# A change to a kernel

A Trainium2 kernel in Tile. Each change is traced through the code before it is run; then its result is given, and at the end why.

## The inputs

From the reference program:

~~~python
D_MODEL = 1024
BATCH = 1
SEQ = 512
DEPTH = 2
HEAD_DIM = 64
Q_BLOCK = 128
MIX_W = 512
N_BRANCH = 4
SWA_HEADS = 8
SWA_KV_HEADS = 2
SWA_WINDOW = 128
CONV_K = 3
NSA_HEADS = 8
NSA_KV_HEADS = 2
CMP_BLOCK = 32
CMP_STRIDE = 16
CMP_HIDDEN = 256
SEL_BLOCK = 64
SEL_TOPK = 16
NSA_WINDOW = 512
RET_HEADS = 4
RET_QK_DIM = 64
RET_V_DIM = 128
RET_CHUNK = 128
ROPE_BASE = 10000.0
D_FF = 2816
EPS = 1e-6
SWA_Q = SWA_HEADS * HEAD_DIM
SWA_KV = SWA_KV_HEADS * HEAD_DIM
NSA_Q = NSA_HEADS * HEAD_DIM
NSA_KV = NSA_KV_HEADS * HEAD_DIM
RET_QK = RET_HEADS * RET_QK_DIM
RET_V = RET_HEADS * RET_V_DIM
IN_WIDTHS = (
    SWA_Q, SWA_KV, SWA_KV,
    MIX_W, MIX_W, MIX_W,
    NSA_Q, NSA_KV, NSA_KV, NSA_KV, NSA_KV, NSA_KV, NSA_KV,
    NSA_HEADS * 3,
    RET_QK, RET_QK, RET_V, RET_V,
    N_BRANCH * D_MODEL,
)
IN_TOTAL = sum(IN_WIDTHS)
SPLIT_POINTS = tuple(int(v) for v in np.cumsum(IN_WIDTHS)[:-1])
kernel_name = "hybrid_parallel_gated_swa_conv_nsa_retention"
~~~

The reference program's inputs, by name, type and shape:

~~~text
x: float32 [1, 512, 1024]
ffn1_norm: float32 [2, 1024]
ffn1_w_gate: float32 [2, 1024, 2816]
ffn1_w_up: float32 [2, 1024, 2816]
ffn1_w_down: float32 [2, 2816, 1024]
mix_norm: float32 [2, 1024]
w_in: float32 [2, 1024, 9240]
merge_gate_bias: float32 [2, 4096]
swa_q_gain: float32 [2, 64]
swa_k_gain: float32 [2, 64]
swa_sinks: float32 [2, 8]
conv_w: float32 [2, 3, 1, 512]
nsa_q_gain: float32 [2, 64]
nsa_k_gain: float32 [2, 3, 64]
cmp_pos_k: float32 [2, 32, 64]
cmp_pos_v: float32 [2, 32, 64]
cmp_wk1: float32 [2, 2048, 256]
cmp_wk2: float32 [2, 256, 64]
cmp_wv1: float32 [2, 2048, 256]
cmp_wv2: float32 [2, 256, 64]
ret_norm_gain: float32 [2, 512]
w_branch: float32 [2, 4, 512, 1024]
w_out: float32 [2, 1024, 1024]
ffn2_norm: float32 [2, 1024]
ffn2_w_gate: float32 [2, 1024, 2816]
ffn2_w_up: float32 [2, 1024, 2816]
ffn2_w_down: float32 [2, 2816, 1024]
~~~

## The kernel

This version passes the check below. Parts that the changes do not touch are left out, as marked.

~~~python
import math
from contextlib import ExitStack
import numpy as np
import concourse.bass as bass
import concourse.tile as tile
from concourse import mybir
F32 = mybir.dt.float32
F32R = mybir.dt.float32r
I32 = mybir.dt.int32
AF = mybir.ActivationFunctionType
OP = mybir.AluOpType
AX = mybir.AxisListType
T = 512
D = 1024
NT = T // 128
KT = D // 128
# ... lines 17 to 28 left out
_CW = dict(ident=128, causal=512, band=256, cmpm=NT * 32, xi=RH, zeta=RH, decay=2, half=32, empty=NT,
           dmask=RH * 128, cos=NT * 32, sin=NT * 32)
_CM = sum(_CW[k] for k in ("causal", "band", "cmpm", "xi", "zeta", "decay", "half", "empty"))
def _consts():
# ... lines 33 to 48 left out
    half = 32
    inv = f(10000.0) ** (-np.arange(half, dtype=f) / f(half))
    ang = (np.arange(T, dtype=f)[:, None] * inv[None, :]).astype(f)
    for nm, v in (("cos", np.cos(ang)), ("sin", np.sin(ang))):
        c[nm] = v.reshape(NT, 128, half).transpose(1, 0, 2).reshape(128, -1)
# ... lines 54 to 58 left out
    c["half"] = np.pad(np.stack([p < 64, p >= 64], 1), ((0, 0), (0, 30)))
    return np.ascontiguousarray(np.concatenate([c[k].astype(f) for k in _CW], 1))
def body(tc, ins, out):
    nc = tc.nc
    pe, dve, act, pool, sp = nc.tensor, nc.vector, nc.scalar, nc.gpsimd, nc.sync
    L = ins["w_in"].shape[0]
    es = ExitStack()
    cp = es.enter_context(tc.tile_pool(name="cp", bufs=1))
    wp = es.enter_context(tc.tile_pool(name="wp", bufs=2))
    pp = es.enter_context(tc.tile_pool(name="pp", bufs=1, space=bass.MemoryType.PSUM))
    def mm_t():
        return pp.tile([128, 512], F32, name="mm", tag="mm", bufs=3)
    def sc_t():
        return pp.tile([128, 512], F32, name="sc", tag="sc", bufs=2)
    def tp_t():
        return pp.tile([128, 512], F32, name="tp", tag="tp", bufs=2)
    def pv_t():
        return pp.tile([128, 512], F32, name="pv", tag="pv", bufs=1)
    def fv(ap):
        return ap.bitcast(F32)
    ident = cp.tile([128, 128], F32, name="ident")
    act.dma_start(ident, ins["consts"][:, :128])
    C = {}
    ones = cp.tile([128, 128], F32, name="ones")
    dve.memset(ones, 1.0)
    xf = ins["x"].rearrange("b t d -> (b t) d")
# ... lines 85 to 99 stand in the diff
            v = fp.tile([128, 128], F32, name="z", tag="z", bufs=2)
            o0 = o = L * KT if names[0] == "mix_norm" else 0
            for nm in names:
                a = ins[nm]
                if nm == "conv_w":
                    a = a.rearrange("l k o (c p) -> (l k o c) p", p=128)
                elif nm.startswith("cmp"):
# ... lines 107 to 109 left out
                (act if first else sp).dma_start(v[o - o0:o - o0 + a.shape[0], :], a)
                VO[nm] = o
                o += a.shape[0]
            n = o - o0
            ps = tp_t()
            pe.transpose(ps[:, :n], v[:n, :], ident[:n, :n])
            dve.tensor_copy(vec[:, o0:o], ps[:, :n])
# ... lines 117 to 129 stand in the diff
            h = [small([128, NT], name="ssh", bufs=2) for _ in range(2)]
            for c in range(2):
                act.activation(junk, xin[c][:, i], AF.Square, accum_out=h[c][:, 0:1])
            dve.tensor_tensor(ss[:, i:i + 1], h[0][:, 0:1], h[1][:, 0:1], op=OP.add)
        norm_end(ss)
    def vcol(nm, i):
        v = vec1 if nm in ("ffn1_norm", "mix_norm", "ffn2_norm", "merge_gate_bias") else vec2
# ... lines 137 to 143 stand in the diff
        dve.tensor_scalar(i, i, -1, 0x5F3759DF, op0=OP.mult, op1=OP.add)
        hv = small([parts, n], F32, "rs_h", 2)
        dve.tensor_scalar(hv, v, -0.5, None, op0=OP.mult)
        y = i.bitcast(F32)
        for k in range(3):
            t = small([parts, n], F32, "rs_t", 2)
            dve.tensor_tensor(t, y, y, op=OP.mult)
            dve.tensor_tensor(t, t, hv, op=OP.mult)
            yn = small([parts, n], F32, f"rs_y{k}", 2)
            dve.scalar_tensor_tensor(yn, t, 1.5, y, op0=OP.add, op1=OP.mult)
            y = yn
        return y
    def raw_t():
        if ph.get("half") is not None:
            r, ph["half"] = ph["half"], None
            return r
        r = wp.tile([128, 4096], F32, name="raw", tag="raw", bufs=2)
        ph["half"] = r[:, 2048:]
        return r[:, :2048]
    def load_pair(wg, wu, p):
        ph["half"] = None
        raw = wp.tile([128, 4096], F32, name="raw", tag="raw", bufs=2).rearrange("p (w k n) -> p w k n", w=2, k=KT)
# ... lines 166 to 180 stand in the diff
    def load(src, k, n):
        raw = raw_t()[:, :k * n].rearrange("p (k n) -> p k n", k=k)
        sp.dma_start(raw, src.rearrange("(k p) n -> p k n", p=128))
        return raw
    def dot(ps, w, a, ks, first, last, n=0):
        whi, wlo = w
        ahi, alo = a
        passes = []
        for kw, ka in ks:
            passes += [(whi[:, kw], ahi[:, ka]), (whi[:, kw], alo[:, ka]), (wlo[:, kw], ahi[:, ka])]
        for j, (x, y) in enumerate(passes):
            pe.matmul(ps, x, y, start=first and j == 0, stop=last and j == len(passes) - 1)
    def weights_fm(src, col0, ntiles, k=KT):
        j = 0
        while j < ntiles:
            m = min(2, ntiles - j)
            raw = ph["raws"].pop(0) if ph["raws"] else load(src[:, col0 + j * 128:col0 + (j + m) * 128], k, m * 128)
            for s in range(m):
                yield split(raw[:, :, s * 128:(s + 1) * 128], (k, 128))
            j += m
    st, ph = {}, {}
    xd = es.enter_context(tc.tile_pool(name="xd", bufs=1, space=bass.MemoryType.DRAM))
    def enter(key, side):
        ph[key + "_cm"] = tc.tile_pool(name=key, bufs=1, side=side, reuse_waits="tile")
        ph[key] = ph[key + "_cm"].__enter__()
# ... lines 206 to 211 stand in the diff
        return cp.tile([128, 2048], F32R, name="E", tag="E", bufs=3)
    def new_norm(comb=False):
        shape = [128, 4, 4, 256] if comb else [128, KT, T]
        st["hi"] = cp.tile(shape, F32R, name="Ahi", tag="Ahi")
        st["lo"] = cp.tile(shape, F32R, name="Alo", tag="Alo")
        st["acc"] = ph["fp"].tile([128, T], F32, name="acc", tag="acc", bufs=1)
        st["order"], ph["sq"] = [], False
# ... lines 219 to 245 stand in the diff
    def factor(u, s, c):
        if u < 4:
            return st["lo" if s else "hi"][:, c, u]
        return st["e"][u - 4][:, s, c]
    def split_in(d, gain):
        XT = ph["XT"]
        act.activation(st["hi"][:, d], XT[:, d], AF.Copy, scale=gain)
        dve.scalar_tensor_tensor(st["lo"][:, d], XT[:, d], gain, fv(st["hi"][:, d]), op0=OP.mult, op1=OP.subtract)
    def norm_in(d, gain, comb=False):
        XT = ph["XT"]
        (comb_in if comb else split_in)(d, gain)
        if not ph["sq"]:
            ph["sq"] = True
            act.activation(st["acc"], XT[:, d], AF.Square)
# ... lines 260 to 266 stand in the diff
            for i in range(NT):
                pe.matmul(ss[:, i:i + 1], st["acc"][:, i * 128:(i + 1) * 128], ones[:, 0:1], start=True, stop=True)
        v = small([128, NT], name="nv", bufs=1)
        dve.tensor_scalar(v, ss, 1.0 / D, EPS, op0=OP.mult, op1=OP.add)
        y = rsqrt(v, NT)
        rc = small([128, NT], name="rc", bufs=1)
        dve.tensor_copy(rc, y)
        dg = ph["fp"].tile([128, T], F32, name="z", tag="z", bufs=2)
        for i in range(NT):
            dve.tensor_scalar(dg[:, i * 128:(i + 1) * 128], ident, rc[:, i:i + 1], None, op0=OP.mult)
        ps = tp_t()
        for i in range(NT):
            s = slice(i * 128, (i + 1) * 128)
            pe.matmul(ps[:, s], ones, dg[:, s], start=True, stop=True)
# ... lines 281 to 405 stand in the diff
        for k, w in list(_CW.items())[1:]:
            if o < _CM:
                C[k] = cst[:, o:o + w]
            o += w
        def p_t():
            return aq.tile([128, 512], F32, name="P", tag="P", bufs=9)
        gt = mp.tile([128, 264], F32, name="gt")
        gq = mp.tile([128, 512], F32, name="w2", tag="w2", bufs=6)
        G, o, oq = {}, 0, 0
        for nm, a in (("swa_q", ins["swa_q_gain"][l]), ("swa_k", ins["swa_k_gain"][l]),
                      ("nsa_q", ins["nsa_q_gain"][l]), ("nsa_k", ins["nsa_k_gain"][l].rearrange("a b -> (a b)")),
                      ("sink", ins["swa_sinks"][l])):
            n = a.shape[0]
# ... lines 419 to 424 left out
            sp.dma_start(G[nm], bass.AP(tensor=a.tensor, offset=a.offset, ap=[[0, 128], [1, n]]))
        dve.tensor_tensor(G["swa_k"], G["swa_k"], G["swa_q"], op=OP.mult)
        nk3 = G["nsa_k"].rearrange("p (a b) -> p a b", a=3)
        dve.tensor_tensor(nk3, nk3, G["nsa_q"][:, None, :].to_broadcast([128, 3, HD]), op=OP.mult)
        nsink = small([128, 8], name="nsink", bufs=1)
        dve.tensor_scalar(nsink, G["sink"], -1.0, None, op0=OP.mult)
        rck = small([128, NT], name="rck", bufs=1)
        dve.tensor_scalar(rck, rc, -0.125, None, op0=OP.mult)
        rkd = small([128, NT], name="rkd", bufs=1)
        dve.tensor_scalar(rkd, rc, 0.125, None, op0=OP.mult)
        r2 = small([128, NT], name="r2", bufs=1)
        dve.tensor_tensor(r2, rc, rc, op=OP.mult)
# ... lines 437 to 443 stand in the diff
            return aq.tile([128, 512], F32, name="ks", tag="ks", bufs=2)
        mark, pv_last = {}, [None]
# ... lines 446 to 452 stand in the diff
                ps = mm_t()
                dot(ps, w, A, ks, True, True)
                yield ps
        def proj_tm(col0, n, between=None):
            ps = [mm_t(), mm_t(), mm_t(), pv_t()]
            for k0 in range(0, KT, 4):
                raw = load(w_in[k0 * 128:(k0 + 4) * 128, col0:col0 + n], 4, n)
                for k1 in range(0, 4, 2):
                    whi, wlo = split(raw[:, k1:k1 + 2, :], (2, n))
                    for i in range(NT):
                        ts = slice(i * 128, (i + 1) * 128)
                        for k in range(2):
                            kk = k0 + k1 + k
                            p = [(A[0][:, kk, ts], whi[:, k]), (A[1][:, kk, ts], whi[:, k]), (A[0][:, kk, ts], wlo[:, k])]
                            for j, (a, w) in enumerate(p):
                                pe.matmul(ps[i][:, :n], a, w, start=kk == 0 and j == 0, stop=kk == KT - 1 and j == 2)
# ... lines 469 to 471 left out
        def conv():
            yh, yl = y_tiles()
            R2 = mp.tile([128, T], F32, name="th", tag="th", bufs=2)
            dve.tensor_tensor(R2, R, R, op=OP.mult)
            gx, gb_, gc = (proj_fm(o_, 4) for o_ in (O_BX, O_BB, O_BC))
            for j0 in (0, 2):
                zs, ys = [], []
                for j in (j0, j0 + 1):
                    z = w2()
                    dve.tensor_tensor(z, next(gx), R2, op=OP.mult)
                    zs.append(z)
                for j, z in zip((j0, j0 + 1), zs):
                    dve.tensor_tensor(z, next(gc), z, op=OP.mult)
                    y = w2()
                    act.activation(y, z, AF.Copy, scale=vcol("conv_w", (l * 3 + 2) * 4 + j))
                    for k in (1, 2):
                        dve.scalar_tensor_tensor(y[:, k:], z[:, :T - k], vcol("conv_w", (l * 3 + 2 - k) * 4 + j), y[:, k:], op0=OP.mult, op1=OP.add)
                    dve.tensor_tensor(y, y, R, op=OP.mult)
                    ys.append(y)
                for j, y in zip((j0, j0 + 1), ys):
                    dve.tensor_tensor(y, next(gb_), y, op=OP.mult)
                    act.activation(yh[:, j], y, AF.Copy)
                    dve.tensor_tensor(yl[:, j], y, fv(yh[:, j]), op=OP.subtract)
            return yh, yl
        def merge(b, y, perm, done=None):
            yh, yl = y
            wb = ins["w_branch"][l, b]
            gen = weights_fm(w_in, O_MG + b * D, KT)
            th = []
            def gate(d):
                ps = mm_t()
                dot(ps, next(gen), A, ks, True, True)
                z = mp.tile([128, T], F32, name="th", tag="th", bufs=2)
                dve.tensor_tensor(z, ps, R, op=OP.mult)
                act.activation(z, z, AF.Tanh, scale=0.5, bias=vcol("merge_gate_bias", (l * 4 + b) * KT + d))
                return z
            for c in range(2):
                raw = raw_t().rearrange("p (k n) -> p k n", k=4)
                cs = slice(c * 512, (c + 1) * 512)
                loaded = False
                for d in range(4 * c, 4 * c + 4):
                    z = gate(d)
                    if not loaded:
                        loaded = True
                        if perm:
                            for g in range(2):
                                sp.dma_start(raw[g * 64:(g + 1) * 64], wb[g * 256:(g + 1) * 256, cs].rearrange("(r d) n -> d r n", d=64))
                        else:
                            sp.dma_start(raw, wb[:, cs].rearrange("(k p) n -> p k n", p=128))
                    s = d - 4 * c
                    whi, wlo = split(raw[:, :, s * 128:(s + 1) * 128], (4, 128))
                    ps = mm_t()
                    for k in range(4):
                        for j, (x, v) in enumerate(((whi, yh), (whi, yl), (wlo, yh))):
                            pe.matmul(ps, x[:, k], v[:, k], start=k == 0 and j == 0, stop=k == 3 and j == 2)
                    if merge.first:
                        dve.scalar_tensor_tensor(merged[:, d], z, 1.0, ps, op0=OP.add, op1=OP.mult)
                    else:
                        dve.scalar_tensor_tensor(z, z, 1.0, ps, op0=OP.add, op1=OP.mult)
# ... lines 531 to 534 left out
        merge.first = True
# ... lines 536 to 540 left out
        def retention(ps_q, ps_k, ps_v, ps_g):
# ... lines 542 to 592 left out
            for i in range(NT):
# ... lines 594 to 617 left out
                for h in range(RH):
                    hs = slice(h * 128, (h + 1) * 128)
# ... lines 620 to 622 left out
                if i < NT - 1:
# ... lines 624 to 627 left out
                    for h in range(RH):
                        rows, c = slice((h % 2) * 64, (h % 2) * 64 + 64), h // 2
                        src = ps[rows, c * 128:(c + 1) * 128]
# ... lines 631 to 644 left out
                for h in range(RH):
                    hs = slice(h * 128, (h + 1) * 128)
# ... lines 647 to 653 left out
        def q_prep(col0, between=None):
            qT, sqs = [], []
            for c, ps in enumerate(proj_fm(col0, 4)):
                sq = w2()
# ... lines 658 to 660 left out
                for h in range(2):
                    src = ps[h * 64:(h + 1) * 64]
# ... lines 663 to 669 left out
                pe.matmul(ps[c * 32:(c + 1) * 32], C["half"], sqs[c], start=True, stop=True, tile_position=(0, c * 32))
            sq = w2()
# ... lines 672 to 684 left out
        def k_scale(src, y, gains, dst):
# ... lines 686 to 690 left out
            hi, lo = (dst[:, s].rearrange("p a (r d) -> p a r d", r=2) for s in range(2))
            act.activation(hi.bitcast(F32R), b, AF.Copy)
            dve.tensor_tensor(lo.bitcast(F32R), b, hi, op=OP.subtract)
        def kv_prep(pk, nt, gains):
# ... lines 695 to 699 left out
            for i in range(NT):
                src = pk[i][:, :256 * nt].rearrange("p (y w n) -> p y w n", y=nt, w=2)
# ... lines 702 to 704 left out
                sq = w2()[:, :128 * nt].rearrange("p (y n) -> p y n", y=nt)
# ... lines 706 to 730 left out
        def soft_g(g, i, qT, rr, kT, s0, n, mask, wts, sink):
            nm = small([128, 4], name="nm", bufs=4)
            dn = small([128, 4], name="dn", bufs=4)
            P = []
# ... lines 735 to 748 left out
            if wts is not None:
# ... lines 750 to 753 left out
        def pv_acc(pv, P, nblk, V, first, last):
            def turn(j):
                pts = []
                for g in range(2):
                    ps = tp_t()
                    for r in range(4):
                        pe.transpose(ps[:, r * 128:(r + 1) * 128], P[4 * g + r][:, j * 128:(j + 1) * 128], ident)
                    pt = aq.tile([128, 512], F32, name="PT", tag="PT", bufs=3)
                    act.activation(pt, ps, AF.Copy)
                    pts.append(pt)
                return pts
            pts = turn(0)
            for j in range(nblk):
                nxt = turn(j + 1) if j + 1 < nblk else None
                for g in range(2):
                    pv_last[0] = pe.matmul(pv[g * 64:(g + 1) * 64], V(g, j), pts[g], start=first and j == 0, stop=last and j == nblk - 1)
                pts = nxt
        def swa_prep():
            return q_prep(O_AQ) + kv_prep(proj_tm(O_AK, 256), 1, [G["swa_k"]])
        def swa(qT, rr, V, kT):
            y = y_tiles()
            for i in range(NT):
                s0, n = (max(i - 1, 0) * 128, 256 if i else 128)
                mask = C["band"] if i else C["band"][:, 128:]
                P = soft(i, qT, rr, kT[0], s0, n, mask, None, True)
                pv = pv_t()
# ... lines 780 to 784 left out
        def compress():
            pos = ("cmp_pos_k", "cmp_pos_v")
            w1 = (ins["cmp_wk1"][l], ins["cmp_wv1"][l])
            H = sc_t()
            Zs = []
            for a, ps in enumerate(proj_fm(O_KC, 2)):
                Zt = b4().rearrange("p (g t) -> p g t", g=2)
                for g in range(2):
                    s = slice(g * 64, g * 64 + 64)
                    dve.tensor_tensor(Zt[0:64, g, :], ps[s], R[s], op=OP.mult)
                    dve.tensor_tensor(Zt[64:128, g, 0:T - 1], ps[s, 1:T], R[s, 1:T], op=OP.mult)
                Z = b4().rearrange("p (m g n) -> p m g n", m=16, g=2)
                dve.memset(Z[:, :, :, 31:32], 0.0)
                for g in range(2):
                    src = bass.AP(tensor=Zt.tensor, offset=Zt[:, g, :].offset, ap=[Zt.ap[0], [2, 16], [16, 31]])
                    pe_ = vec2[:, VO[pos[a]] + l * 16:VO[pos[a]] + l * 16 + 16]
                    dve.tensor_tensor(Z[:, :, g, 0:31], src, pe_[:, :, None].to_broadcast([128, 16, 31]), op=OP.add)
                Zs.append(Z)
            yield None
            for a in range(2):
                for m0 in range(0, 16, 8):
                    raw = load(w1[a][m0 * 128:(m0 + 8) * 128, :], 8, 256)
                    for m in range(m0, m0 + 8):
                        par = m % 2
                        pe.matmul(H[par * 64:(par + 1) * 64, a * 256:(a + 1) * 256], Zs[a][:, m].rearrange("p g n -> p (g n)"), raw[:, m - m0], start=m < 2, stop=m >= 14)
                    yield None
            hh, t = w2()[:, :256], w2()[:, :256]
            for a in range(2):
                rows, cs = slice(a * 64, (a + 1) * 64), slice(a * 256, (a + 1) * 256)
                act.activation(hh[rows], H[64:128, cs], AF.Copy)
                dve.tensor_tensor(hh[rows], H[0:64, cs], hh[rows], op=OP.add)
            dve.tensor_tensor(t, hh, hh, op=OP.mult)
            dve.tensor_scalar(t, t, 0.044715, 1.0, op0=OP.mult, op1=OP.add)
            dve.tensor_tensor(t, t, hh, op=OP.mult)
            act.activation(t, t, AF.Tanh, scale=math.sqrt(2.0 / math.pi))
            dve.scalar_tensor_tensor(t, t, 1.0, hh, op0=OP.add, op1=OP.mult)
            ps = tp_t()
            for c in range(2):
# ... lines 823 to 829 stand in the diff
            for a in range(2):
                for c in range(2):
                    pe.matmul(ps[0:64, a * 64:(a + 1) * 64], hT[:, c, a * 64:(a + 1) * 64], w2t[:, a, c], start=c == 0, stop=c == 1)
            kc = w2()[0:64, 0:128]
            act.activation(kc, ps[0:64, 0:128], AF.Copy)
            vb = mp.tile([64, 128], F32, name="vb")
# ... lines 836 to 840 left out
            sq = w2()[0:64, 0:64]
            s1 = small([64, 1], name="kss1", bufs=1)
            act.activation(sq, kc[:, 0:64], AF.Square, accum_out=s1)
            dve.tensor_scalar(s1, s1, 1.0 / HD, EPS, op0=OP.mult, op1=OP.add)
            k_scale(kc[:, None, 0:64], rsqrt(s1, 1, 64), [nk3[:, 0]], stk)
            kcT = mp.tile([128, 2, 64], F32R, name="kcT")
            ps = tp_t()
            for s in range(2):
                pe.transpose(ps[:, s * 64:(s + 1) * 64], stk[:, s, 0], ident[:64, :64])
            act.activation(kcT.rearrange("p g (s n) -> p g s n", s=2), ps[:, 0:128].rearrange("p (s g n) -> p g s n", s=2, g=2), AF.Copy)
            yield kcT, vb
        def nsa(gates):
# ... lines 853 to 860 left out
            for i in range(NT):
                n = (i + 1) * 128
                pv = pv_t()
                ps = sc_t()
# ... lines 865 to 868 left out
                dve.tensor_tensor(x, sh[:, :, 1], cm[:, i, None, :].to_broadcast([128, 8, 32]), op=OP.add)
                dve.tensor_tensor(x, sh[:, :, 0], x, op=OP.add)
                dve.tensor_tensor(x, x, rr[:, i, :, None].to_broadcast([128, 8, 32]), op=OP.mult)
                nm = small([128, 8], name="cnm", bufs=2)
                dve.tensor_reduce(nm, x, axis=AX.X, op=OP.min)
                dve.tensor_scalar(nm, nm, C["empty"][:, i:i + 1], None, op0=OP.min)
                dve.tensor_tensor(x, x, nm[:, :, None].to_broadcast([128, 8, 32]), op=OP.subtract)
                xf_ = x.rearrange("p h n -> p (h n)")
                act.activation(xf_, xf_, AF.Exp, scale=-1.0)
                dn = small([128, 8], name="cdn", bufs=2)
                dve.tensor_reduce(dn, x, axis=AX.X, op=OP.add)
# ... lines 880 to 884 left out
                for g in range(2):
                    dve.tensor_tensor(pc[:, :, g], x[:, 4 * g:4 * g + 4], w[:, 4 * g:4 * g + 4, None].to_broadcast([128, 4, 32]), op=OP.mult)
                ps = tp_t()
                for r in range(4):
                    pe.transpose(ps[0:64, r * 128:(r + 1) * 128], pc[:, r].rearrange("p g n -> p (g n)"), ident)
                pt = aq.tile([128, 512], F32, name="PT", tag="PT", bufs=3)
                act.activation(pt[0:64], ps[0:64], AF.Copy)
                pe.matmul(pv, vb, pt[0:64], start=True, stop=False)
                mask = C["causal"][:, 512 - n:]
                for ty in range(2):
                    P = soft(i, qT, rr, kT[ty], 0, n, mask, g3[:, i, :, 1 + ty], False)
# ... lines 896 to 900 left out
        st["rch"] = rch
# ... lines 902 to 905 left out
        with tc.issue_after(mark["swa"].ins):
            yd, gates = retention(lambda: proj_tm(O_CG, 280), lambda: proj_tm(O_DK, 256), lambda: proj_tm(O_DV, 512), lambda: proj_tm(O_DG, 512))
        merge(0, ya, True)
        with tc.issue_after(mark["ret"].ins):
            yc = nsa(gates)
        leave("aq")
        merge(3, yd, False)
        m = [], []
        def out_in(d):
            if d % 2 == 0:
                for t in m:
                    t.append(b4().rearrange("p (k t) -> p k t", k=2).bitcast(F32R))
            hi, lo = (t[d // 2][:, d % 2] for t in m)
# ... lines 919 to 940 stand in the diff
            pe.transpose(ps[:, i * 128:(i + 1) * 128], ph["XT"][:, d, i * 128:(i + 1) * 128], ident)
        o_ = ph["fp"].tile([128, T], F32, name="z", tag="z", bufs=2)
# ... lines 943 to 974 stand in the diff
_INS = ["x", "ffn1_norm", "ffn1_w_gate", "ffn1_w_up", "ffn1_w_down", "mix_norm", "w_in", "merge_gate_bias",
        "swa_q_gain", "swa_k_gain", "swa_sinks", "conv_w", "nsa_q_gain", "nsa_k_gain", "cmp_pos_k", "cmp_pos_v",
        "cmp_wk1", "cmp_wk2", "cmp_wv1", "cmp_wv2", "ret_norm_gain", "w_branch", "w_out",
        "ffn2_norm", "ffn2_w_gate", "ffn2_w_up", "ffn2_w_down"]
def build(shapes):
    import concourse.bacc as bacc
    nc = bacc.Bacc("TRN2", target_bir_lowering=False, num_devices=1, dynamic_dma_scratch_size=1024)
    ins = {n: nc.dram_tensor(f"in_{n}_dram", s, F32, kind="ExternalInput").ap() for n, s in shapes.items()}
    out = nc.dram_tensor("out_0_dram", shapes["x"], F32, kind="ExternalOutput").ap()
    with tile.TileContext(nc) as tc:
        body(tc, ins, out)
    return nc
def kernel(**inputs):
# ... lines 988 to 990 left out
    nc = build({n: a.shape for n, a in arrays.items()})
    r = run_bass_kernel_spmd(nc, [{f"in_{n}_dram": a for n, a in arrays.items()}], core_ids=[0])
    return r.results[0]["out_0_dram"]
~~~

## The check

Each version is built for the chip and then run in the instruction-level simulator with its race detector on. The run must end, and the outputs must be finite and agree with the reference within bounds. A version can fail by a data race, a semaphore race, a deadlock, NaN or inf, wrong values, a read of memory that it has not written, or a refusal by the build. The simulator fills memory that was never written with NaN and refuses most reads of bytes that still belong to an earlier tile. Tile gives a tile its slot at its first write; tiles of one tag take their slots in the order in which the code first writes them, while other ready work may be reordered; a deadlock over slots is found when the kernel is built. The race detector takes semaphore waits and drains, with what follows from them, as order. Queue order serves between TensorE's matmuls and transposes, except in the row-tile case below; on another engine it does not order a compute instruction's write after an earlier compute instruction's read, whatever the distance. It also counts as data races, when nothing orders them, two engines on one PSUM bank and 32-partition quadrant, reads included; two matmuls from different row tiles of one tiling mode into one bank and quadrant; and two Pool instructions in which different Q7 cores both read or both write the same 16 partitions, the cores being counted from each operand's start partition. A wait on an engine's compute instruction covers its earlier compute instructions. Most reads of SBUF or PSUM bytes last written under another tensor's name are refused, padding included.

## Change 1, to the kernel above

~~~diff
--- before.py
+++ after.py
@@ -85,15 +85,13 @@
     VO = {}
     vec1 = cp.tile([128, 128], F32, name="vec1")
     vec2 = cp.tile([128, 128], F32, name="vec2")
-    def start():
+    def start(F):
         ph["raws"] = []
         fp = ph["fp"]
-        xin = [ph["hp"].tile([128, 2048], F32, name="O", tag="O", bufs=2).rearrange("p (i d) -> p i d", i=NT) for _ in range(2)]
+        xin = [ph["hp"].tile([128, 2048], F32, name="h", tag="h", bufs=4).rearrange("p (i d) -> p i d", i=NT) for _ in range(2)]
         for c in range(4):
             cs = slice((c % 2) * 256, (c % 2 + 1) * 256)
             sp.dma_start(xin[c // 2][:, :, cs], xf.rearrange("(i p) d -> p i d", p=128)[:, :, c * 256:(c + 1) * 256])
-            if c == 1:
-                ph["pair"] = load_pair(ins["ffn1_w_gate"][0], ins["ffn1_w_up"][0], 0)
         for names in ((vec1, "ffn1_norm"), (vec1, "mix_norm", "ffn2_norm", "merge_gate_bias"), (vec2, "conv_w", "cmp_pos_k", "cmp_pos_v")):
             vec, names = names[0], names[1:]
             first = names == ("ffn1_norm",)
@@ -117,13 +115,17 @@
         gb = VO["merge_gate_bias"]
         dve.tensor_scalar(vec1[:, gb:gb + L * 32], vec1[:, gb:gb + L * 32], 0.5, None, op0=OP.mult)
         XT = ph["XT"]
+        F.prep(3)
         new_norm(True)
         for d in range(KT):
             ps = mm_t()
             for i in range(NT):
                 pe.transpose(ps[:, i * 128:(i + 1) * 128], xin[d // 4][:, i, (d % 4) * 128:(d % 4 + 1) * 128], ident)
-            dve.tensor_copy(XT[:, d, :], ps)
-            comb_in(d, vcol("ffn1_norm", d))
+            comb_in(d, vcol("ffn1_norm", d), ps)
+            act.activation(XT[:, d, :], ps, AF.Copy)
+        return lambda: first_norm(xin)
+    def first_norm(xin):
+        fp = ph["fp"]
         ss = small([128, NT], name="ss", bufs=1)
         for i in range(NT):
             junk = fp.tile([128, T], F32, name="z", tag="z", bufs=2)
@@ -137,7 +139,7 @@
         return v[:, VO[nm] + i:VO[nm] + i + 1]
     def small(shape, dt=F32, name="sm", bufs=6):
         n = int(np.prod(shape[1:]))
-        return wp.tile([shape[0], n], dt, name=name, tag=name, bufs=bufs)
+        return (ph.get("mx") or wp).tile([shape[0], n], dt, name=name, tag=name, bufs=bufs)
     def rsqrt(v, n, parts=128):
         i = small([parts, n], I32, "rs_i", 2)
         dve.tensor_scalar(i, v.bitcast(I32), 1, None, op0=OP.logical_shift_right)
@@ -166,15 +168,15 @@
         for i, w in enumerate((wg, wu)):
             sp.dma_start(raw[:, i], w[:, p * 256:(p + 1) * 256].rearrange("(k p) n -> p k n", p=128))
         return raw
-    def split(src, shape):
+    def split(src, shape, hurry=True):
         n = shape[0] * shape[1]
         pool = wp
         if ph.get("two"):
             ph["flip"] = not ph.get("flip", False)
-            pool = ph["hp"] if ph["flip"] else wp
+            pool = ph["fp"] if ph["flip"] else wp
         hi = pool.tile([128, 1024], F32R, name="whi", tag="whi", bufs=2)[:, :n].rearrange("p (a b) -> p a b", a=shape[0])
         lo = pool.tile([128, 1024], F32R, name="wlo", tag="wlo", bufs=2)[:, :n].rearrange("p (a b) -> p a b", a=shape[0])
-        with tc.high_priority():
+        with tc.high_priority() if hurry else ExitStack():
             act.activation(hi, src, AF.Copy)
             dve.tensor_tensor(lo, src, fv(hi), op=OP.subtract)
         return hi, lo
@@ -206,6 +208,7 @@
         return ph[key]
     def leave(key):
         ph[key + "_cm"].__exit__(None, None, None)
+        ph[key] = None
     def open_x():
         ph["XT"] = enter("fp", "right").tile([128, KT, T], F32, name="XT")
     def e_t():
@@ -219,27 +222,29 @@
         if comb:
             st["e"] = [e_t().rearrange("p (s c t) -> p s c t", s=2, c=4) for _ in range(3)]
     def stage_t():
-        if "mx" in ph and ph["mx"] is not None:
-            return ph["mx"].tile([128, 2048], F32R, name="y0", tag="y0").bitcast(F32)
+        if ph.get("mb") is not None:
+            return ph["mb"].tile([128, 2048], F32R, name="y0", tag="y0").bitcast(F32)
         return ph["hp"].tile([128, 2048], F32, name="O", tag="O", bufs=2)
-    def comb_in(d, gain):
-        XT, c = ph["XT"], d // 2
+    def comb_in(d, gain, src=None):
+        c = d // 2
         if c not in st["order"]:
             st["order"].append(c)
             st["cf"] = stage_t().rearrange("p (u t) -> p u t", u=8)
         F = st["cf"]
-        x = XT[:, d].rearrange("p (h t) -> p h t", h=2)
+        x = (ph["XT"][:, d] if src is None else src).rearrange("p (h t) -> p h t", h=2)
         if d % 2 == 0:
             act.activation(F[:, 0:8:7], x, AF.Copy, scale=gain)
             return
         act.activation(F[:, 1:6:4], x, AF.Copy, scale=gain)
+        hi, lo, e = st["hi"][:, c], st["lo"][:, c], st["e"]
+        act.activation(hi[:, 0:2], F[:, 0:2], AF.Copy)
         dve.tensor_tensor(F[:, 4], F[:, 5], F[:, 7], op=OP.subtract)
         dve.scalar_tensor_tensor(F[:, 2], F[:, 4], -1.0, F[:, 0], op0=OP.mult, op1=OP.subtract)
+        dve.tensor_tensor(lo[:, 0:2], F[:, 0:2], fv(hi[:, 0:2]), op=OP.subtract)
         dve.tensor_tensor(F[:, 3], F[:, 0], F[:, 7], op=OP.subtract)
+        act.activation(hi[:, 2:4], F[:, 2:4], AF.Copy)
         dve.scalar_tensor_tensor(F[:, 6], F[:, 2], -1.0, F[:, 1], op0=OP.mult, op1=OP.subtract)
-        hi, lo, e = st["hi"][:, c], st["lo"][:, c], st["e"]
-        act.activation(hi, F[:, 0:4], AF.Copy)
-        dve.tensor_tensor(lo, F[:, 0:4], fv(hi), op=OP.subtract)
+        dve.tensor_tensor(lo[:, 2:4], F[:, 2:4], fv(hi[:, 2:4]), op=OP.subtract)
         for u in range(3):
             act.activation(e[u][:, 0, c], F[:, 4 + u], AF.Copy)
             dve.tensor_tensor(e[u][:, 1, c], F[:, 4 + u], fv(e[u][:, 0, c]), op=OP.subtract)
@@ -260,7 +265,7 @@
         else:
             sq = ph["fp"].tile([128, T], F32, name="z", tag="z", bufs=2)
             act.activation(sq, XT[:, d], AF.Square)
-            dve.tensor_tensor(st["acc"], st["acc"], sq, op=OP.add)
+            pool.tensor_tensor(st["acc"], st["acc"], sq, op=OP.add)
     def norm_end(ss=None):
         if ss is None:
             ss = tp_t()[:, :NT]
@@ -281,125 +286,169 @@
         R = cp.tile([128, T], F32, name="R", tag="R")
         act.activation(R, ps, AF.Copy)
         st["R"], st["rc"] = R, rc
-    def ffn(wg, wu, wd, done):
-        R, fp, hp, XT = st["R"], ph["fp"], ph["hp"], ph["XT"]
+    AHEAD = 3
+    class Line:
+        def __init__(self):
+            self.items, self.ready, self.got = [], 0, []
+        def add(self, prep, run):
+            self.items.append((prep, run))
+        def prep(self, n):
+            while self.ready < min(n, len(self.items)):
+                self.got.append(self.items[self.ready][0]())
+                self.ready += 1
+        def go(self, nxt=None):
+            n = len(self.items)
+            for i in range(n):
+                self.prep(i + 1 + AHEAD)
+                if nxt and i + 1 + AHEAD > n:
+                    nxt.prep(i + 1 + AHEAD - n)
+                self.items[i][1](self.got[i])
+                self.got[i] = None
+    def ffn(wg, wu, wd, norm, done):
         NP = FT // 2
-        ph["two"] = True
-        order = st["order"]
-        def h_t():
-            return hp.tile([128, 2, 2, T], F32R, name="h", tag="h", bufs=3)
+        main, tail = Line(), Line()
+        raws, hs, rawds = {}, {}, {}
         def s_t():
-            return hp.tile([128, 1024], F32, name="s", tag="s", bufs=3).rearrange("p (a b) -> p a b", a=8)
+            return ph["fp"].tile([128, 1024], F32, name="s", tag="s", bufs=3).rearrange("p (a b) -> p a b", a=8)
         def snap(ps, name):
-            t = hp.tile([128, T], F32, name=name, tag=name, bufs=1)
+            t = ph["hp"].tile([128, T], F32, name=name, tag=name, bufs=1)
             act.activation(t, ps, AF.Copy)
             return t
+        def half(t):
+            return t.rearrange("p (w t) -> p w t", w=2)
+        def blocks(p):
+            if p not in raws:
+                raws[p] = load_pair(wg, wu, p)
+            v = raws[p].rearrange("p w (c b) (a n) -> p (w c) b a n", b=2, a=2)
+            return [[v[:, :, b, a] for b in range(2)] for a in range(2)]
         def product(ps, w, u, first, last):
             whi, wlo = w
             n = 0
-            for c in order:
+            for c in st["order"]:
                 for x, s in ((whi, 0), (whi, 1), (wlo, 0)):
                     for g in range(2):
                         pe.matmul(ps[:, g * 256:(g + 1) * 256], x[:, g * 4 + c], factor(u, s, c), start=first and n == 0,
                                   stop=last and n >= 22, skip_group_check=True)
                         n += 1
-        hs = []
-        def down_load(f0, nf, d0):
-            n = 2048 // nf
-            raw = hp.tile([128, 2048], F32, name="rawd", tag="rawd").rearrange("p (k n) -> p k n", k=nf)
-            sp.dma_start(raw, wd[f0 * 128:(f0 + nf) * 128, d0 * 128:d0 * 128 + n].rearrange("(k p) n -> p k n", p=128))
+        def sum_t(a, b):
+            t = s_t()
+            dve.tensor_tensor(t, a, b, op=OP.add)
+            return t
+        def step(p):
+            v = {}
+            def unit(src):
+                return split(src, (8, 128), False)
+            def p1():
+                v["X"] = blocks(p)
+                return unit(v["X"][0][0])
+            def p2():
+                if p + 1 < NP:
+                    blocks(p + 1)
+                return unit(v["X"][0][1])
+            def p6():
+                v["s1"] = sum_t(v["X"][1][0], v["X"][1][1])
+                v["s2"] = sum_t(v["s1"], v["X"][0][0])
+                return unit(v["s2"])
+            def p7():
+                return unit(sum_t(v["X"][0][0], v["X"][1][0]))
+            def p3():
+                return unit(sum_t(v["s2"], v["X"][0][1]))
+            def p4():
+                return unit(v["X"][1][1])
+            def r1(w):
+                v["x"] = sc_t()
+                product(v["x"], w, 0, True, False)
+                v["sn1"] = snap(v["x"], "sn1")
+            def r2(w):
+                py = pv_t()
+                product(py, w, 1, True, True)
+                v["O"] = ph["hp"].tile([128, 2048], F32, name="O", tag="O", bufs=2).rearrange("p (w f h t) -> p w f h t", w=2, f=2, h=2)
+                dve.tensor_tensor(v["O"][:, :, 0, 0], half(py), half(v["sn1"]), op=OP.add)
+                if p == 0:
+                    norm()
+            def r6(w):
+                product(v["x"], w, 2, False, False)
+                v["U"] = snap(v["x"], "sn2")
+            def r5(w):
+                v["z"] = tp_t()
+                product(v["z"], w, 3, True, False)
+                v["Z"] = snap(v["z"], "sn3")
+            def r7(w):
+                product(v["x"], w, 4, False, False)
+                dve.scalar_tensor_tensor(v["O"][:, :, 1, 1], half(v["x"]), -1.0, half(v["Z"]), op0=OP.mult, op1=OP.subtract)
+            def r3(w):
+                product(v["z"], w, 5, False, True)
+                dve.tensor_tensor(v["O"][:, :, 0, 1], half(v["z"]), half(v["U"]), op=OP.add)
+            def r4(w):
+                O = v["O"]
+                product(v["x"], w, 6, False, True)
+                act.activation(O[:, :, 1, 0], half(v["x"]), AF.Copy, scale=-1.0)
+                og, ou = (O[:, w].rearrange("p f h t -> p f (h t)") for w in range(2))
+                rb = st["R"][:, None, :].to_broadcast([128, 2, T])
+                dve.tensor_tensor(og, og, rb, op=OP.mult)
+                act.activation(og, og, AF.Silu)
+                dve.tensor_tensor(ou, ou, rb, op=OP.mult)
+                dve.tensor_tensor(ou, ou, og, op=OP.mult)
+                h = ph["hp"].tile([128, 2, 2, T], F32R, name="h", tag="h", bufs=4)
+                hs[p] = h
+                act.activation(h[:, 0], ou, AF.Copy)
+                dve.tensor_tensor(h[:, 1], ou, fv(h[:, 0]), op=OP.subtract)
+            a, b = down_at.get(p, ([], []))
+            main.add(p1, r1)
+            main.add(p2, r2)
+            main.add(p6, r6)
+            for q in a:
+                main.add(*q)
+            main.add(lambda: unit(v["s1"]), r5)
+            main.add(p7, r7)
+            for q in b:
+                main.add(*q)
+            main.add(p3, r3)
+            main.add(p4, r4)
+        def down_load(f0, nf, d0, nd):
+            raw = ph["hp"].tile([128, 2048], F32, name="rawd", tag="rawd")[:, :nf * nd * 128].rearrange("p (k n) -> p k n", k=nf)
+            sp.dma_start(raw, wd[f0 * 128:(f0 + nf) * 128, d0 * 128:(d0 + nd) * 128].rearrange("(k p) n -> p k n", p=128))
             return raw
-        def down_mm(ps, w, j, f0, nf, first, last):
-            whi, wlo = w
-            for k in range(nf):
-                h = hs[(f0 + k) // 2]
-                b = (f0 + k) % 2
-                for n, (x, s) in enumerate(((whi, 0), (whi, 1), (wlo, 0))):
-                    pe.matmul(ps, x[:, k, j * 128:(j + 1) * 128], h[:, s, b], start=first and k == 0 and n == 0, stop=last and k == nf - 1 and n == 2)
-        def add(d, ps):
-            dve.scalar_tensor_tensor(XT[:, d], ps, 0.5, XT[:, d], op0=OP.mult, op1=OP.add)
-        def down_unit(raw, q, f0, d0):
-            w = split(raw[:, :, q * 256:(q + 1) * 256], (4, 256))
-            for j in range(2):
-                ps = mm_t()
-                down_mm(ps, w, j, f0, 4, True, True)
-                add(d0 + 2 * q + j, ps)
+        def down_unit(f0, nf, d0, nd, l0, ln, end):
+            def prep():
+                key = (f0, l0)
+                if key not in rawds:
+                    rawds[key] = down_load(f0, nf, l0, ln)
+                return split(rawds[key][:, :, (d0 - l0) * 128:(d0 - l0 + nd) * 128], (nf, nd * 128), False)
+            def run(w):
+                whi, wlo = w
+                for j in range(nd):
+                    ps = mm_t()
+                    for k in range(nf):
+                        h, b = hs[(f0 + k) // 2], (f0 + k) % 2
+                        for n, (x, s) in enumerate(((whi, 0), (whi, 1), (wlo, 0))):
+                            pe.matmul(ps, x[:, k, j * 128:(j + 1) * 128], h[:, s, b], start=k == 0 and n == 0, stop=k == nf - 1 and n == 2)
+                    XT = ph["XT"]
+                    dve.scalar_tensor_tensor(XT[:, d0 + j], ps, 0.5, XT[:, d0 + j], op0=OP.mult, op1=OP.add)
+                    if end:
+                        done(d0 + j)
+            return prep, run
+        down_at = {}
+        for p0 in (0, 2):
+            for k in range(2):
+                down_at[p0 + 2 + k] = tuple([down_unit(2 * p0, 4, 4 * k + 2 * q, 2, 4 * k, 4, False)] for q in range(2))
+        for k in range(2):
+            down_at[7 + k] = tuple([down_unit(8, 6, 4 * k + 2 * q + j, 1, 4 * k + 2 * q, 2, False) for j in range(2)] for q in range(2))
         for p in range(NP):
-            raw = ph.pop("pair") if "pair" in ph else load_pair(wg, wu, p)
-            v = raw.rearrange("p w (c b) (a n) -> p (w c) b a n", b=2, a=2)
-            X = [[v[:, :, b, a] for b in range(2)] for a in range(2)]
-            f0, d0 = 4 * (p // 2 - 1), 4 * (p % 2)
-            if p >= 2:
-                rawd = down_load(f0, 4, d0)
-            def add_w(a, b):
-                t = s_t()
-                with tc.high_priority():
-                    dve.tensor_tensor(t, a, b, op=OP.add)
-                return t
-            px = sc_t()
-            product(px, split(X[0][0], (8, 128)), 0, True, False)
-            s1 = snap(px, "sn1")
-            py = pv_t()
-            product(py, split(X[0][1], (8, 128)), 1, True, True)
-            O = hp.tile([128, 2048], F32, name="O", tag="O", bufs=2).rearrange("p (w f h t) -> p w f h t", w=2, f=2, h=2)
-            def half(t):
-                return t.rearrange("p (w t) -> p w t", w=2)
-            dve.tensor_tensor(O[:, :, 0, 0], half(py), half(s1), op=OP.add)
-            w1 = add_w(X[1][0], X[1][1])
-            w2_ = add_w(w1, X[0][0])
-            product(px, split(w2_, (8, 128)), 2, False, False)
-            U = snap(px, "sn2")
-            if p >= 2:
-                down_unit(rawd, 0, f0, d0)
-            pz = tp_t()
-            product(pz, split(w1, (8, 128)), 3, True, False)
-            Z = snap(pz, "sn3")
-            w3 = add_w(X[0][0], X[1][0])
-            product(px, split(w3, (8, 128)), 4, False, False)
-            dve.scalar_tensor_tensor(O[:, :, 1, 1], half(px), -1.0, half(Z), op0=OP.mult, op1=OP.subtract)
-            if p >= 2:
-                down_unit(rawd, 1, f0, d0)
-            w4 = add_w(w2_, X[0][1])
-            product(pz, split(w4, (8, 128)), 5, False, True)
-            dve.tensor_tensor(O[:, :, 0, 1], half(pz), half(U), op=OP.add)
-            product(px, split(X[1][1], (8, 128)), 6, False, True)
-            act.activation(O[:, :, 1, 0], half(px), AF.Copy, scale=-1.0)
-            og, ou = (O[:, w].rearrange("p f h t -> p f (h t)") for w in range(2))
-            rb = R[:, None, :].to_broadcast([128, 2, T])
-            dve.tensor_tensor(og, og, rb, op=OP.mult)
-            act.activation(og, og, AF.Silu)
-            dve.tensor_tensor(ou, ou, rb, op=OP.mult)
-            dve.tensor_tensor(ou, ou, og, op=OP.mult)
-            h = h_t()
-            hs.append(h)
-            act.activation(h[:, 0], ou, AF.Copy)
-            dve.tensor_tensor(h[:, 1], ou, fv(h[:, 0]), op=OP.subtract)
-        f0 = 4 * (NP // 2 - 1)
-        rawd = down_load(f0, 4, 4)
-        ws = [split(rawd[:, :, q * 256:(q + 1) * 256], (4, 256)) for q in range(2)]
-        rawd = down_load(f0 + 4, 2, 0)
-        for q in range(2):
-            ps = [mm_t(), mm_t()]
-            for j in range(2):
-                down_mm(ps[j], ws[q], j, f0, 4, True, False)
-            if q == 0:
-                w = split(rawd[:, :, 512:1024], (2, 512))
-            for j in range(2):
-                down_mm(ps[j], w, 2 * q + j, f0 + 4, 2, False, True)
-                add(4 + 2 * q + j, ps[j])
-                done(4 + 2 * q + j)
-        w = split(rawd[:, :, 0:512], (2, 512))
-        for d in range(4):
-            ps = mm_t()
-            down_mm(ps, w, d, f0 + 4, 2, True, True)
-            add(d, ps)
-            done(d)
-        ph["two"] = False
-    def mixer(l, spill):
+            step(p)
+        for d in range(KT):
+            tail.add(*down_unit(14, 8, d, 1, d // 2 * 2, 2, True))
+        return main, tail
+    def ffn_run(F, nxt=None):
+        ph["two"] = True
+        main, tail = F
+        main.go(tail)
+        tail.go(nxt[0] if nxt else None)
+    def mixer(l, spill, F):
         A, R, rc = (st["hi"], st["lo"]), st["R"], st["rc"]
         w_in = ins["w_in"][l]
         ks = [(k, k) for k in range(KT)]
-        mp, aq = enter("mx", "left"), enter("aq", "right")
+        mb, mp, aq = enter("mb", "left"), enter("mx", "left"), enter("aq", "right")
         cst = mp.tile([128, _CM], F32, name="cst")
         sp.dma_start(cst, ins["consts"][:, 128:128 + _CM])
         o = 0
@@ -437,7 +486,7 @@
         dve.tensor_scalar(r2, r2, 1.0 / HD, None, op0=OP.mult)
         merged = mp.tile([128, KT, T], F32, name="merged")
         def b4():
-            return mp.tile([128, 1024], F32, name="b4", tag="b4", bufs=9)
+            return mb.tile([128, 1024], F32, name="b4", tag="b4", bufs=9)
         def w2():
             return mp.tile([128, 512], F32, name="w2", tag="w2", bufs=6)
         def ks_t():
@@ -446,7 +495,7 @@
         ny = [0]
         def y_tiles():
             ny[0] += 1
-            y = (e_t(), e_t() if ny[0] % 2 else mp.tile([128, 2048], F32R, name="y0", tag="y0"))
+            y = (e_t(), e_t() if ny[0] % 2 else mb.tile([128, 2048], F32R, name="y0", tag="y0"))
             return tuple(t.rearrange("p (k t) -> p k t", k=4) for t in y)
         def proj_fm(col0, ntiles):
             for w in weights_fm(w_in, col0, ntiles):
@@ -823,7 +872,7 @@
                 pe.transpose(ps[:, c * 128:(c + 1) * 128], t[:, c * 128:(c + 1) * 128], ident)
             hT = w2()[:, :256].rearrange("p (c n) -> p c n", c=2)
             act.activation(hT.rearrange("p c n -> p (c n)"), ps[:, :256], AF.Copy, scale=0.5)
-            w2t = mp.tile([128, 2, 2, 64], F32, name="cw2")
+            w2t = p_t()[:, :256].rearrange("p (a c d) -> p a c d", a=2, c=2)
             for a, nm in enumerate(("cmp_wk2", "cmp_wv2")):
                 sp.dma_start(w2t[:, a], ins[nm][l].rearrange("(c p) d -> p c d", p=128))
             ps = tp_t()
@@ -919,22 +968,33 @@
             act.activation(hi, merged[:, d], AF.Copy)
             dve.tensor_tensor(lo, merged[:, d], fv(hi), op=OP.subtract)
         merge(2, yc, True, out_in)
+        leave("mx")
         open_x()
         XT = ph["XT"]
         for d in range(KT):
             sp.dma_start(XT[:, d], spill[:, d])
+        ph["two"] = True
         new_norm(True)
-        for d, (whi, wlo) in enumerate(weights_fm(ins["w_out"][l], 0, KT)):
-            ps = mm_t()
-            for k in range(KT):
-                hi, lo = (t[k // 2][:, k % 2] for t in m)
-                for j, (x, v) in enumerate(((whi, hi), (whi, lo), (wlo, hi))):
-                    pe.matmul(ps, x[:, k], v, start=k == 0 and j == 0, stop=k == KT - 1 and j == 2)
-            dve.scalar_tensor_tensor(XT[:, d], ps, 0.5, XT[:, d], op0=OP.mult, op1=OP.add)
-            norm_in(d, vcol("ffn2_norm", l * KT + d), True)
-        norm_end()
-        leave("mx")
-        ph["mx"] = None
+        line, raws = Line(), {}
+        def out_unit(d):
+            def prep():
+                if d // 2 not in raws:
+                    raws[d // 2] = load(ins["w_out"][l][:, d // 2 * 256:(d // 2 + 1) * 256], KT, 256)
+                return split(raws[d // 2][:, :, d % 2 * 128:(d % 2 + 1) * 128], (KT, 128), d < 4)
+            def run(w):
+                whi, wlo = w
+                ps = mm_t()
+                for k in range(KT):
+                    hi, lo = (t[k // 2][:, k % 2] for t in m)
+                    for j, (x, v) in enumerate(((whi, hi), (whi, lo), (wlo, hi))):
+                        pe.matmul(ps, x[:, k], v, start=k == 0 and j == 0, stop=k == KT - 1 and j == 2)
+                dve.scalar_tensor_tensor(XT[:, d], ps, 0.5, XT[:, d], op0=OP.mult, op1=OP.add)
+                norm_in(d, vcol("ffn2_norm", l * KT + d), True)
+            return prep, run
+        for d in range(KT):
+            line.add(*out_unit(d))
+        line.go(F[0])
+        leave("mb")
     def flush(d):
         ps = mm_t()
         for i in range(NT):
@@ -943,32 +1003,43 @@
         act.activation(o_, ps, AF.Copy)
         of = out.rearrange("b (i p) d -> p (b i) d", p=128)
         act.dma_start(of[:, :, d * 128:(d + 1) * 128], o_.rearrange("p (i d) -> p i d", i=NT))
+    spills = [xd.tile([128, KT, T], F32, name="xs", tag=f"xs{l}") for l in range(L)]
+    def to_mix(l):
+        def done(d):
+            sp.dma_start(spills[l][:, d], ph["XT"][:, d])
+            if d == 0:
+                new_norm()
+            norm_in(d, vcol("mix_norm", l * KT + d))
+        return done
+    def to_next(l):
+        def done(d):
+            if l == L - 1:
+                flush(d)
+                return
+            if d == 0:
+                new_norm(True)
+            norm_in(d, vcol("ffn1_norm", (l + 1) * KT + d), True)
+        return done
+    def weights(n, l):
+        return (ins[f"ffn{n}_w_{k}"][l] for k in ("gate", "up", "down"))
     open_x()
     enter("hp", "left")
-    start()
+    first = []
+    F = ffn(*weights(1, 0), lambda: first[0](), to_mix(0))
+    ph["two"] = True
+    first.append(start(F[0]))
     for l in range(L):
-        spill = xd.tile([128, KT, T], F32, name="xs", tag=f"xs{l}")
-        def to_mix(d, l=l):
-            sp.dma_start(spill[:, d], ph["XT"][:, d])
-            if d == 4:
-                new_norm()
-            norm_in(d, vcol("mix_norm", l * KT + d))
-        ffn(ins["ffn1_w_gate"][l], ins["ffn1_w_up"][l], ins["ffn1_w_down"][l], to_mix)
+        ffn_run(F)
+        ph["two"] = False
         norm_end()
         leave("hp")
         leave("fp")
-        mixer(l, spill)
+        F = ffn(*weights(2, l), norm_end, to_next(l))
+        mixer(l, spills[l], F)
         enter("hp", "left")
-        def to_next(d, l=l):
-            if l == L - 1:
-                flush(d)
-                return
-            if d == 4:
-                new_norm(True)
-            norm_in(d, vcol("ffn1_norm", (l + 1) * KT + d), True)
-        ffn(ins["ffn2_w_gate"][l], ins["ffn2_w_up"][l], ins["ffn2_w_down"][l], to_next)
-        if l < L - 1:
-            norm_end()
+        nxt = ffn(*weights(1, l + 1), norm_end, to_mix(l + 1)) if l < L - 1 else None
+        ffn_run(F, nxt)
+        F = nxt
     leave("hp")
     leave("fp")
     es.close()
~~~

### Trace

1. Hunks in order.
- `start(F)`: `xin` moves from hp tag "O" to tag "h" (bufs 4). The early `load_pair` goes. `F.prep(3)` is added. `comb_in` reads PSUM `ps`, and XT is written by ACT. The norm part becomes `first_norm`, run later.
- `small`: takes pool mx when it is open, else wp.
- `split`: alternates fp/wp instead of hp/wp; high priority becomes optional.
- `leave`: sets the key to None. `stage_t` uses mb "y0" or hp "O". `comb_in` writes hi/lo in two halves.
- `norm_in`: the `acc` add moves to Pool.
- `ffn`: becomes two `Line`s of (prep, run); h has 4 slots; the down projection covers f 0-3, 4-7, 8-13, 14-21.
- `mixer`: new pool mb for b4 and y0; `w2t` is a P tile; mx is left before `open_x`; w_out becomes a Line.
- Driver: `spills`, `to_mix`, `to_next` with `d == 0`, and `nxt` chained.

2. Can `xin` and h share tag "h"? Both are 2048 fp32 per partition. xin0 and xin1 take slots 0 and 1, h0 and h1 take 2 and 3, h2 takes slot 0. The last reads of `xin` are in `first_norm`, called in `r2` of p=0, while h0 is written in `r4` of p=0. h2 comes after them in code, so its slot can come free.

3. `comb_in` order. d even writes F0, F7; d odd writes F1, F5. `hi[:, 0:2]` reads F0, F1, both written. F4=F5-F7, F2=-F4-F0, F3=F0-F7 all precede `act.activation(hi[:, 2:4], F[:, 2:4], AF.Copy)`. F6 reads F2, F1. The values equal the old ones. Reading `ps` in PSUM from ACT is legal, and ps is fully transposed first. XT gets the same data by ACT copy, before the first add into XT at p=2.

4. `small`: could a tile made in mx outlive it? `rc` comes from `norm_end`, called with mx None both times (before `mixer`, and in ffn2 after `leave("mx")`), so it lies in wp. `rck`, `rkd`, `r2` are mixer-local, and the out line calls no `small`. Closed by `ph[key] = None`.

5. Weight slots. `self.prep(i + 1 + AHEAD)` precedes run i, so units i..i+3 are live: four. Every prep does exactly one `split`, alternating fp and wp with 2 buffers each, so four slots. Unit i+4 is prepared after run i is emitted. At the end of the out line (n=8, i=7), `nxt.prep(3)` leaves three live, and `main.go` begins with prep(4). The same handover links main to tail and tail to nxt.

6. Raw slots, bufs 2. `p2` loads pair p+1 into the slot of p-1, whose last reader is `p4`'s prep of step p-1, earlier in code. In the out line, even with a leftover half, four loads span at most three raw tiles. The fourth load is in prep 7 (i=3), after the splits of units 0 and 1. `blocks(0)` of F comes at i=5, after the prep of unit 7 at i=4. `blocks(1)` comes at i=6. All overwritten halves have their splits emitted before.

7. Tag "s", bufs 3, four tiles a step: s1, s2, t7, t3. t3 takes s1's slot; s1's readers are the s2 sum and `unit(v["s1"])`, both prepped before p3. The next s1 takes s2's slot, read last by t3's sum. No cycle.

8. h with 4 slots, main n = 77+16 = 93. Down at p=2,3 reads h0,h1; h4 is written in `r4` of p=4 in h0's slot. Down at p=4,5 reads h2,h3; h6 and h7 follow. Down at p=7,8 reads `hs[4..6]`; h8 takes h4's slot in `r4` of p=8, and both down lists of p=8 are added ahead of `r4`. h9, h10 take h5, h6. The tail reads f 14..21, h7..h10: four live. Is each f and d covered once? At p=7,8 the d index is 4k+2q+j, giving 0..7; the tail is d 0..7. f ranges sum to 4+4+6+8 = 22. Complete.

9. rawd: sizes 4·512=2048, 6·256=1536, 8·256=2048, all ≤ 2048. One slot; each new key is loaded by the first prep that needs it, after all splits of the former. Split widths 4·256, 6·128, 8·128 are ≤ 1024. Tail preps run while hp is open; F's preps in the out line touch only wp and fp, so hp being closed there does no harm.

10. Products. PSUM x takes units 0, 2, 4, 6 and z takes 3, 5 with the old snapshots between, so the sums match the old code: r6 snaps U before r5, r7 subtracts Z, r3 adds U. `start` stands only on n==0 of the first product; it clears the bank's bits and g=1's columns overwrite, as the Trainium skill's PSUM page states. `norm()` at p=0 sits with x open, but its matmuls go to tp banks, not the sc bank. R is set there and read in `r4`.

11. Does deferring the norm lose `acc`, `order` or A? `new_norm` for the next stage runs in the tail at `d == 0`, after all main products are emitted. `acc` of `to_next` is read by `norm_end` in the next main at p=0, before another `new_norm`. `factor` and `st["order"]` are read at run time, with all four pairs complete.

12. The Pool add: `acc` and `sq` are SBUF fp32, a legal GPSIMD `tensor_tensor`. All operands begin at partition 0, so each Q7 core reads and writes only its own 16 partitions. The cross-core hazard of the skill's GPSIMD page does not arise, and Tile supplies waits toward ACT and PE. The name `pool` in `norm_in` is the engine; the pool variable inside `split` is local.

13. Pool nesting: left mb then mx; right aq. aq leaves, mx leaves, fp opens right, mb leaves last, hp opens left. Proper stack order. `m` tiles and "y0" are in mb, still open; `merged` is last read in `out_in`, before `leave("mx")`.

14. `w2t = p_t()[:, :256]`: 2·2·64 = 256 columns, both halves filled by DMA before the matmuls. It is used at once in `compress`, with aq open; nine slots against eight P tiles of one soft pass leave one.

15. Space outside the mixer, bytes per partition. cp: 2048 (four 128-wide) + 24576 E + 32768 hi/lo + 2048 R = 61440. wp: 32768 + 16384 = 49152, smalls 17 slots of 32 = 544. fp: 16384 + 2048 + 4096 + 16384 + 12288 = 51200. hp: 6144 + 16384 + 32768 + 8192 = 63488. Sum 225824. With 224 KiB active and a 1024-byte scratch, about 228,200 remain; about 2,400 spare. Tight, but it fits as far as the printed tiles show. Out phase: 61440+49696+45056+51200 = 207392, fine.

16. Could unhurried splits after hurried ones deadlock? d<4 are hurried and come first, later ones are plain; the tag order follows the code either way, and every slot's former readers precede it in code.

17. No fault was found. The riskiest new access is h8 into h4's slot, closed by `for q in b: main.add(*q)` ahead of `main.add(p4, r4)`. The tight space sum and unseen scheduling over reused pools are the remaining doubt. The forecast is a pass.

Verdict before the run: it passes the check (chance of passing: 80 in 100).

### Result

The version passed the check.

## Why change 1 passed

A near version deadlocked:

~~~text
DeadlockException: Deadlock detected!
Tile O_140 (needed by I-141, InstActivation from kernel.py::236) is waiting for a slot of tag 'O' (without tag= or offset=, a tile's tag is its name) of pool 'hp' (bufs=2); all of that tag's slots are held by O_81, O_82.
Tile mm_172 (needed by I-173, InstMatmult from kernel.py::123) is waiting for a slot of tag 'mm' (without tag= or offset=, a tile's tag is its name) of pool 'pp' (bufs=3); all of that tag's slots are held by mm_135, mm_143, mm_164.
[cut]
~~~

From that version to this one:

~~~diff
--- before.py
+++ after.py
@@ -89,5 +89,5 @@
         ph["raws"] = []
         fp = ph["fp"]
-        xin = [ph["hp"].tile([128, 2048], F32, name="O", tag="O", bufs=2).rearrange("p (i d) -> p i d", i=NT) for _ in range(2)]
+        xin = [ph["hp"].tile([128, 2048], F32, name="h", tag="h", bufs=4).rearrange("p (i d) -> p i d", i=NT) for _ in range(2)]
         for c in range(4):
             cs = slice((c % 2) * 256, (c % 2 + 1) * 256)
~~~

The easiest place to break was start-up. `comb_in(d, vcol("ffn1_norm", d), ps)` now reads PSUM directly, so a `mm` slot stays held until the staging writes into F have run. `stage_t` takes F from pool hp, tag "O", bufs=2.

The near version kept both `xin` tiles in that tag. Its message shows O_81 and O_82 (likely `xin`) holding both slots while O_140 waits. mm_172 waits behind mm_135, mm_143 and mm_164, likely the tiles of d=3 and d=0, 1, 2. Those `mm` tiles need F. F needs an `xin` slot. `xin` still has transposes from d=3 on, which need `mm`. The deferred `first_norm(xin)` reads `xin` later still.

Before the change, `xin` also sat in "O". There `dve.tensor_copy(XT[:, d, :], ps)` released the `mm` tile without F, because `comb_in` read XT.

The line that keeps it right is `name="h", tag="h", bufs=4` for `xin`. The four staging tiles then rotate through two free "O" slots. h0 and h1 use the other two "h" slots, and h2 is first written after `first_norm` in code order. The rule is that, when all of its tag's slots are held, as in the message, a tile waits for a slot until every access to an old tile that holds one is done. Tile finds the cycle at build time.

On a chip. No chip run of this version is shown, and a pass in the simulator leaves that open.

The trace in hindsight. The forecast was right, but the trace closed only part of the real risk. Step 2 came nearest: it showed that h2 follows the last reads of `xin`. It never asked what else needed tag "O" or that `comb_in` now holds `mm`. Step 16 gave the right criterion, "every slot's former readers precede it in code", without applying it to `stage_t`. Step 17 named h8 as riskiest; the near run points to start-up.

Step 4 is false in "both times": the printed code has four uses of `norm_end`, in `first_norm`, before `mixer`, and passed to `ffn` twice. In all of them mx is closed. The totals of step 15 recount as 225824 and 207392. Step 14's eight P tiles rest partly on left-out lines. The pass settles the space and slot doubts.

To carry over. When a consumer is changed to read a PSUM tile directly, or a last read is deferred, list the slots its output needs and check that no holder of those slots has later readers that wait on the same PSUM tag.
